# A change to a kernel

A Trainium2 kernel in raw Bass. Each change is traced through the code before it is run; then its result is given, and at the end why.

## The inputs

From the reference program:

~~~python
D_MODEL = 1024
BATCH = 1
SEQ = 256
DEPTH = 1
EPS = 1e-5
HYENA_WIDTH = D_MODEL // 2
SHORT_CONV = 3
FILTER_EMB_DIM = 17
FILTER_BANDS = (FILTER_EMB_DIM - 1) // 2
FILTER_HIDDEN = 64
DECAY_TARGET = 1e-2
FAST_DECAY_PCT = 0.3
SLOW_DECAY_PCT = 1.5
ATTN_HEADS = 4
ATTN_HEAD_DIM = 64
ATTN_V_DIM = 2 * ATTN_HEAD_DIM
ATTN_WIDTH = ATTN_HEADS * ATTN_V_DIM
Q_BLOCK = 128
N_BRANCHES = 2
IN_COLS = 3 * HYENA_WIDTH + 3 * ATTN_WIDTH + N_BRANCHES * D_MODEL
N_EXPERTS = 32
TOP_K = 4
D_EXPERT = D_MODEL
SWIGLU_LIMIT = 7.0
SWIGLU_ALPHA = 1.702
EXPERT_BLOCK = 256
kernel_name = "hybrid_hyena_diffattn_moe_adaln"
~~~

The reference program's inputs, by name, type and shape:

~~~text
x: float32 [1, 256, 1024]
c: float32 [1, 1024]
w_ada: float32 [1, 1024, 6144]
b_ada: float32 [1, 6144]
norm_mix_g: float32 [1, 1024]
w_in: float32 [1, 1024, 5120]
b_in: float32 [1, 5120]
hy_conv_w: float32 [1, 3, 1536]
hy_conv_b: float32 [1, 1536]
filt_w1: float32 [1, 17, 64]
filt_b1: float32 [1, 64]
filt_w2: float32 [1, 64, 64]
filt_b2: float32 [1, 64]
filt_w3: float32 [1, 64, 64]
filt_b3: float32 [1, 64]
filt_w4: float32 [1, 64, 1024]
filt_freq: float32 [1, 64]
hy_d_skip: float32 [1, 512]
lambda_qk: float32 [1, 4, 64]
attn_subln_g: float32 [1, 128]
w_hy_out: float32 [1, 512, 1024]
w_attn_out: float32 [1, 512, 1024]
w_mix_out: float32 [1, 1024, 1024]
norm_ffn_g: float32 [1, 1024]
w_router: float32 [1, 1024, 32]
b_router: float32 [1, 32]
w_gate_up: float32 [1, 32, 1024, 2048]
b_gate_up: float32 [1, 32, 2048]
w_down: float32 [1, 32, 1024, 1024]
b_down: float32 [1, 32, 1024]
final_norm_g: float32 [1024]
~~~

## The kernel

This version passes the check below. Parts that the changes do not touch are left out, as marked.

~~~python
import math
from contextlib import ExitStack
import concourse.bass as bass
from concourse import mybir
F32 = mybir.dt.float32
I32 = mybir.dt.int32
ALU = mybir.AluOpType
ACT = mybir.ActivationFunctionType
AX = mybir.AxisListType
P = 128
D = 1024
L = 256
TT = L // P
KD = D // P
HW = 512
CT = HW // P
HEADS = 4
E = 32
TOPK = 4
FE = 1024
SLOTS = 64
ITEMS = 48
EXTRA = ITEMS - E
EPS = 1e-5
LAM_INIT = 0.2
SLOPES = [2.0 ** (-8.0 * (h + 1) / HEADS) for h in range(HEADS)]
TWO_PI = 2.0 * math.pi
TAB = {}
# ... lines 29 to 33 left out
TABW = _at
def host_tables():
    import numpy as np
    t = np.arange(L)
    f = np.arange(L)
    ang = 2.0 * np.pi * np.outer(t, f) / (2 * L)
    dft = np.concatenate([np.cos(ang), np.sin(ang)], axis=1)
    dft[:, L] = np.cos(np.pi * t)
    wt = np.full(2 * L, 2.0)
    wt[0] = wt[L] = 1.0
    inv = (dft * wt[None, :] / (2 * L)).T
    tl = np.linspace(0.0, 1.0, L, dtype=np.float32)[:, None]
    w = (np.float32(2.0 * math.pi) * np.arange(L, dtype=np.float32)[:, None] / np.float32(L)).astype(np.float32)
    fr = np.linspace(1e-4, 7, 8, dtype=np.float32)[None, :]
    z = np.concatenate([tl, np.cos(fr * w), -np.sin(fr * w)], axis=1)
    deltas = np.linspace(math.log(1e-2) / 1.5, math.log(1e-2) / 0.3, HW, dtype=np.float32)
    decay = np.exp(-tl * np.abs(deltas))
    back = decay.copy()
    back[0] = 0.0
    tab = np.zeros((P, TABW), np.float32)
    put = lambda n, v: tab.__setitem__((slice(None), slice(TAB[n][0], TAB[n][0] + TAB[n][1])), v)
    r = np.arange(P)
    put("ident", np.eye(P))
    put("tri", (r[:, None] < r[None, :]).astype(np.float32))
    put("iota", r[None, :])
    put("ones", 1.0)
    put("lane", r[:, None])
    put("lane32", r[:, None] % E)
    put("erev", E - np.arange(E)[None, :])
    put("odd", 1 + 2 * np.arange(8)[None, :])
    put("quad", (r[:, None] % E == np.arange(E)[None, :]).astype(np.float32))
    put("item", np.arange(ITEMS)[None, :])
    dist = np.abs(np.arange(L)[:, None] - np.arange(L)[None, :]).reshape(TT, P, L)
    put("dist", dist.transpose(1, 0, 2).reshape(P, TT * L))
    c = lambda a: np.ascontiguousarray(a, np.float32)
    return {"t_small": tab, "t_dft": c(dft), "t_inv": c(inv), "t_z": c(z.T),
            "t_decay": c(np.stack([decay, back]))}
def build(nc, a, out):
    with ExitStack() as ctx:
        regions = {}
        top = [0]
        def region(name, words):
            regions[name] = (top[0], words)
            top[0] += words
        for name, words in (
                ("ring", 24576), ("dft", 1024), ("inv", 1024), ("qm", 2048), ("ur", 12 * 258), ("uc", 3072),
                ("kf", 2560), ("x", 2048), ("adr", 1536), ("on", 512), ("xn", 2048), ("ht", 2048),
                ("kt", 1024), ("ve", 1024), ("sc", 1024), ("at", 512), ("ab", 512),
# ... lines 82 to 85 left out
        arena = ctx.enter_context(nc.sbuf_tensor("arena", [P, top[0]], F32))
        table_i = ctx.enter_context(nc.sbuf_tensor("table_i", [1, 64], I32))
        ps = ctx.enter_context(nc.psum_tensor("ps", [P, 8, 512], F32))
        def at(name, off=0, words=None):
            o, w = regions[name]
            words = w - off if words is None else words
            assert off + words <= w, name
            return arena[:, o + off:o + off + words]
        def tab(name):
            o, w = TAB[name]
            return at("tab", o, w)
        def span(name, off, words):
            o = regions[name][0] + off
            return arena[:, o:o + words]
        ident, tri, iota, ones, lane = tab("ident"), tab("tri"), tab("iota"), tab("ones"), tab("lane32")
        dist = tab("dist").rearrange("p (q k) -> p q k", q=TT)
        ring = [at("ring", 4096 * s, 4096) for s in range(6)]
        NJ, NC = 4, 2
        gu_a = ring[:NJ]
        gu_b = [span("dft", 0, 4096), span("ur", 4096, 4096), span("ur", 0, 4096), span("x", 0, 4096)]
        dn_row = ring[NJ:NJ + NC]
        last_row = [at("ring", 2048 * c, 2048) for c in range(4)]
        fgB = at("ring", 4096 * 2, D)
        junk = at("ring", 4096 * 3, 2048)
        y = b_down = span("prm", 0, D)
        x = at("x").rearrange("p (t d) -> p t d", t=TT)
        xn = at("xn").rearrange("p (t d) -> p t d", t=TT)
        gate_hy = at("xn").rearrange("p (c t) -> p c t", c=KD)
        hT = at("ht").rearrange("p (k t) -> p k t", k=KD)
        uraw = at("ur").rearrange("p (c t) -> p c t", c=12)
        Y = at("ur", 0, 2048).rearrange("p (f c) -> p f c", f=4)
# ... lines 117 to 120 left out
        y_hyT, y_atT = x0T, x1T
        gate_at = [ucv[:, 8 + i, :] if i < 4 else at("ur", 2048 + 256 * (i - 4), 256) for i in range(KD)]
        w4 = at("ur", 0, 1024)
        kplus = at("ur", 1024, 1024).rearrange("p (t c) -> p t c", t=TT)
# ... lines 125 to 151 left out
        def tiny(words):
            o = tiny_at[0]
            tiny_at[0] += words
            return at("tiny", o, words)
# ... lines 156 to 167 left out
        M = tiny(64).rearrange("p (t e) -> p t e", t=TT)
        G = tiny(64).rearrange("p (t e) -> p t e", t=TT)
# ... lines 170 to 180 left out
        GT = at("at", 0, 256)
# ... lines 182 to 195 left out
        C_C, C_BHY, C_BQ, C_BK, C_BG, C_W, C_CB, C_DS, C_SG, C_F = 0, 8, 20, 24, 28, 44, 80, 92, 96, 97
        def col(c, p0=0, p1=P):
            return prmT[p0:p1, c:c + 1]
        def sem(name):
            return ctx.enter_context(nc.semaphore(name))
        names = """tab_in x_in prm_in filt_in decay_in dft_in inv_in ada_in lam_in bv_in br_in wr_in gain_in
# ... lines 202 to 206 left out
            u_ps u_sb v_sb vT_rdy vt_ps vt_sb V_ps Y_rdy yT_ps yhy_rdy lam_a lam_e
            s_ps s_sb negm_rdy exp_done a_rdy aT_ps aT_sb o_ps o_sq on_rdy oT_ps oT_sb
            rb_ps rb_sb pj_ps pj_sb gat_rdy mix_ps x1_rdy x2_rdy x1_sq rs_rdy xs_rdy x1T_ps bc_sb
            x1T_dve x1T_act part_ps part_sb log_ps top_rdy top_exp m_rdy rank_ps cnt_ps cnt_sb ex_ps g_all gt_ps gt_sb tables h2_rdy
            gu_used dn_used tr_done sc_done ga_done pt_done
            g_rdy sig_rdy act_rdy actT_rdy y_rdy ga_sb pt_sb sel_rdy wt_rdy mask_rdy
            sc_tile fin_sq fin_rdy dve_step act_step dve_loop pool_step""".split()
        S = {n: sem(n) for n in names}
        s_front = [sem(f"front_in{j}") for j in range(6)]
        s_gua = [sem(f"gate_up_a_in{j}") for j in range(NJ)]
        s_gub = [sem(f"gate_up_b_in{j}") for j in range(NJ)]
        s_dn = [sem(f"down_in{c}") for c in range(NC)]
        pj_bank = (0, 1, 4, 5)
        class Steps:
            def __init__(self, eng, s, base=0):
                self.eng, self.s, self.base, self.n = eng, s, base, 0
            def __call__(self, ins):
                ins.then_inc(self.s, 1)
                self.n += 1
                self.eng.wait_ge(self.s, self.base + self.n)
            def start(self, ins):
                ins.then_inc(self.s, 1)
                self.n += 1
        def sig(eng, ins, name, value):
            ins.then_inc(S[name], 1)
            eng.wait_ge(S[name], value)
# ... lines 233 to 242 left out
        def block_source(b):
            kind, i, j = b
            if kind == "ada":
                return w_ada[0, 256 * j:256 * (j + 1), 2048 * i:2048 * (i + 1)].rearrange("(k p) n -> p k n", p=P)
            if kind == "in":
                return w_in[0, :, 512 * i:512 * (i + 1)].rearrange("(k p) n -> p k n", p=P)
            if kind == "hy":
                return a["w_hy_out"][0].rearrange("(k p) n -> p k n", p=P)
            if kind == "att":
                return a["w_attn_out"][0].rearrange("(k p) n -> p k n", p=P)
            return a["w_mix_out"][0, 512 * i:512 * (i + 1), :].rearrange("(k p) n -> p k n", p=P)
        def block_view(b):
            kind = b[0]
            k = {"ada": 2, "in": 8, "hy": 4, "att": 4, "mix": 4}[kind]
            return ring[where[b] % 6].rearrange("p (k n) -> p k n", k=k)
        w_gu, w_dn = a["w_gate_up"], a["w_down"]
        block = ctx.enter_context(nc.Block())
        @block.sync
        def _(sp):
            def wait_used(b):
                kind, i, j = b
                if kind == "ada":
                    sp.wait_ge(S["ada_used"], 4 * i + j + 1)
                elif kind == "in":
                    sp.wait_ge(S["u_ps"], 2 * i + 2)
                elif kind == "mix":
                    sp.wait_ge(S["mix_ps"], i + 3)
                else:
                    sp.wait_ge(S["pj_ps"], KD)
            sp.dma_start(at("tab"), a["t_small"]).then_inc(S["tab_in"], 16)
            sp.wait_ge(S["prm_zero"], 1)
            rows = lambda v: v.rearrange("(r n) -> r n", n=P)
            pieces = [(C_C, 8, rows(a["c"][0])), (C_BHY, 20, rows(a["b_in"][0, 0:2560])),
                      (C_BG, 16, rows(a["b_in"][0, 3072:5120])),
                      (C_W, 36, a["hy_conv_w"][0].rearrange("j (r n) -> (j r) n", n=P)), (C_CB, 12, rows(a["hy_conv_b"][0])),
                      (C_DS, 4, rows(a["hy_d_skip"][0])), (C_SG, 1, a["attn_subln_g"])]
            for r0, n, src in pieces:
                sp.dma_start(prm[r0:r0 + n, :], src).then_inc(S["prm_in"], 16)
            for r, name in ((C_F, "filt_b1"), (C_F + 1, "filt_b2"), (C_F + 2, "filt_b3"), (C_F + 3, "filt_freq")):
                sp.dma_start(prm[r:r + 1, 0:64], a[name]).then_inc(S["prm_in"], 16)
            for n, b in enumerate(blocks):
                if n >= 6:
                    wait_used(blocks[n - 6])
                sp.dma_start(block_view(b), block_source(b)).then_inc(s_front[n % 6], 16)
                if n == 0:
                    sp.dma_start(decay, a["t_decay"].rearrange("s (t p) c -> p s t c", p=P)).then_inc(S["decay_in"], 16)
                elif n == 2:
                    sp.dma_start(dft, a["t_dft"].rearrange("(t p) f -> p t f", p=P)).then_inc(S["dft_in"], 16)
            def gate_up(dst, landed, expert, j):
                src = w_gu[expert, j] if isinstance(expert, int) else w_gu[bass.ds(expert, 1), j]\
                    .rearrange("o p n -> p (o n)")
                sp.dma_start(dst, src).then_inc(landed, 16)
            def down(c, expert):
                src = w_dn[expert, c] if isinstance(expert, int) else w_dn[bass.ds(expert, 1), c]\
                    .rearrange("o p n -> p (o n)")
                sp.dma_start(dn_row[c], src).then_inc(s_dn[c], 16)
            last_use = {n % 6: n for n in range(len(blocks))}
            for f in sorted(range(6), key=lambda s: last_use[s]):
                if blocks[last_use[f]] == ("mix", 0, 0):
                    sp.wait_ge(S["s_ps"], 2 * HEADS)
                    gate_up(gu_b[0], s_gub[0], 1, 0)
                    sp.wait_ge(S["pj_sb"], KD)
                    gate_up(gu_b[1], s_gub[1], 1, 1)
                    sp.dma_start(b_down[0:E, :], a["b_down"][0]).then_inc(S["bd_in"], 16)
                wait_used(blocks[last_use[f]])
                if f < NJ:
                    gate_up(gu_a[f], s_gua[f], 0, f)
                else:
                    down(f - NJ, 0)
            sp.wait_ge(S["mix_ps"], 4)
            gate_up(gu_b[2], s_gub[2], 1, 2)
            sp.wait_ge(S["res_ps"], 1)
            sp.wait_ge(S["xs_rdy"], TT)
            sp.wait_ge(S["bc_sb"], 8)
            gate_up(gu_b[3], s_gub[3], 1, 3)
            def pair_of(p, e_a, e_prev, e_b):
                for j in range(NJ):
                    sp.wait_ge(S["gu_used"], p * 8 + (j - 7))
                    gate_up(gu_a[j], s_gua[j], e_a, j)
                for c in range(NC):
                    sp.wait_ge(S["dn_used"], p * 4 + (c - 3))
                    down(c, e_prev)
                for j in range(NJ):
                    sp.wait_ge(S["gu_used"], p * 8 + (j - 3))
                    gate_up(gu_b[j], s_gub[j], e_b, j)
                for c in range(NC):
                    sp.wait_ge(S["dn_used"], p * 4 + (c - 1))
                    down(c, e_a)
            def expert_of(index):
                return sp.value_load(table_i[0:1, bass.ds(index, 1)], min_val=0, max_val=E - 1)
            pair_of(1, 2, 1, 3)
            sp.wait_ge(S["tables"], 2)
            n_pairs = sp.value_load(table_i[0:1, 48:49], min_val=E // 2, max_val=ITEMS // 2)
            with sp.Fori(2, n_pairs) as p:
                pair_of(p, expert_of(p * 2), expert_of(p * 2 - 1), expert_of(p * 2 + 1))
            q = sp.value_load(table_i[0:1, 49:50], min_val=E // 2 - 1, max_val=ITEMS // 2 - 1)
            e_b = expert_of(q * 2 + 1)
            sp.wait_ge(S["gu_used"], q * 8 + 4)
            for c in range(4):
                sp.dma_start(last_row[c], w_dn[bass.ds(e_b, 1), c // 2, :, 2048 * (c % 2):2048 * (c % 2 + 1)]
                             .rearrange("o p n -> p (o n)")).then_inc(s_gua[c], 16)
            sp.dma_start(fgB, a["final_norm_g"][:].partition_broadcast(P)).then_inc(S["fg_in"], 16)
            for t in range(TT):
                for h in range(2):
                    sp.wait_ge(S["fin_rdy"], 2 * t + h + 1)
                    sp.dma_start(out[0, t * P:(t + 1) * P, 512 * h:512 * (h + 1)], fin[:, t, 512 * h:512 * (h + 1)])\
                        .then_inc(S["out_done"], 16)
            sp.wait_ge(S["out_done"], 16 * TT * 2)
        @block.gpsimd
        def _(pool):
# ... lines 353 to 365 left out
        def _(pe):
            mm = pe.matmul
            def bank(b, n=512, o=0):
                return ps[:, b, o:o + n]
            def front_in(b):
                n = where[b]
                pe.wait_ge(s_front[n % 6], 16 * (n // 6 + 1))
                return block_view(b)
# ... lines 374 to 382 left out
            def ada_first(b, js):
                for j in js:
                    w = front_in(("ada", 0, j))
                    for kk in range(2):
                        k = 2 * j + kk
                        for q in range(4):
                            last = mm(ps[32 * q:32 * q + 32, b, :], cs[:, k, :], w[:, kk, q * 512:(q + 1) * 512],
                                      start=(k == 0), stop=(k == KD - 1))
                    last.then_inc(S["ada_used"], 1)
            def ada_pair(g, b, pair):
                pe.wait_ge(S["weighted"], 2 * (g - 1) + pair + 1)
                w = block_view(("ada", g, 2 * pair))
                for q in range(4):
                    last = mm(ps[32 * q:32 * q + 32, b, :], ones[:, 0:32], w[:, 0, q * 512:(q + 1) * 512],
                              start=(pair == 0), stop=(pair == 1))
                last.then_inc(S["ada_used"], 2)
            def ada_cols(g, b):
                for j in range(4):
                    last = pe.transpose(bank(b, 128, j * 128), adr[g][:, j * P:(j + 1) * P], ident)
                return last
            def rows_turned(ks):
                for k in ks:
                    for t in range(TT):
                        last = pe.transpose(bank(k // 2, 128, (k % 2) * 256 + t * 128), xn[:, t, k * P:(k + 1) * P],
                                            ident)
                return last
# ... lines 409 to 422 left out
            def spectrum(b, f0, taps):
                for t in range(TT):
                    last = mm(bank(b), dft[:, t, f0:f0 + P], taps[:, t, :], start=(t == 0), stop=(t == TT - 1))
                return last
# ... lines 427 to 439 left out
            def unit(n):
                blk, half = n // 2, n % 2
                w = front_in(("in", blk, 0))
                if n >= 3:
# ... lines 444 to 446 left out
                    else:
                        pe.wait_ge(S["u_sb"], m + 1 if m < 10 else m - 1)
                b = n % 3
                if blk == 5:
# ... lines 451 to 492 left out
            def scores(j):
                t, h = j // HEADS, j % HEADS
                if j >= 2:
                    pe.wait_ge(S["s_sb"], j - 1)
                for c in range(2):
                    last = mm(bank(4 + j % 2, 256, c * 256), qm[:, h, c, t * P:(t + 1) * P], kT[:, h, :],
                              start=True, stop=True)
                last.then_inc(S["s_ps"], 1)
            def weights_T(j):
                pe.wait_ge(S["a_rdy"], j + 1)
                if j >= 2:
                    pe.wait_ge(S["aT_sb"], j - 1)
                for k in range(TT):
                    last = pe.transpose(bank(3, 128, (j % 2) * 256 + k * 128), ab[j % 2][:, k * P:(k + 1) * P], ident)
                last.then_inc(S["aT_ps"], 1)
            def values(j):
                t, h = j // HEADS, j % HEADS
                pe.wait_ge(S["aT_sb"], j + 1)
                for k in range(TT):
                    last = mm(bank(6 + t, 128, h * 128), aT[j % 2][:, k, :], ve[:, k, h * P:(h + 1) * P],
                              start=(k == 0), stop=(k == TT - 1))
                last.then_inc(S["o_ps"], 1)
# ... lines 515 to 555 left out
            def heads_turned(t):
                pe.wait_ge(S["on_rdy"], t + 1)
                for h in range(HEADS):
                    last = pe.transpose(bank(3, 128, h * 128), on[:, h * P:(h + 1) * P], ident)
                last.then_inc(S["oT_ps"], 1)
            def project(i, src, w, o):
                for k in range(CT):
                    last = mm(bank(pj_bank[i % 4], 256, o), w[:, k, i * P:(i + 1) * P], src[:, k, :],
                              start=(k == 0), stop=(k == CT - 1))
                return last
# ... lines 566 to 581 left out
            def mixed(t, h, k):
                return mm(bank(2 * t + h), merged[:, k, t * P:(t + 1) * P], mix[k // 4][:, k % 4, h * 512:(h + 1) * 512],
                          start=(k == 0), stop=(k == KD - 1))
# ... lines 585 to 593 left out
            def residual_turned(b, t, half):
                for kk in range(4):
                    k = 4 * half + kk
                    last = pe.transpose(bank(b, 128, kk * 128), x[:, t, k * P:(k + 1) * P], ident)
                return last
# ... lines 599 to 607 left out
            def router_parts(t):
                for kk in range(2):
                    for q in range(4):
                        last = mm(ps[32 * q:32 * q + 32, 4, 0:P], wr_scaled[:, 2 * q + kk, :],
                                  hT[:, 2 * q + kk, t * P:(t + 1) * P], start=(kk == 0), stop=(kk == 1))
                last.then_inc(S["part_ps"], 1)
            def router_sum(t):
                pe.wait_ge(S["part_sb"], t + 1)
                return mm(bank(5, E, E * t), part[:, t * P:(t + 1) * P], tab("quad"), start=True, stop=True)
# ... lines 617 to 640 left out
            def gather(p):
                pe.wait_ge(S["sel_rdy"], p + 1)
                for half in range(2):
                    b = 7 - half
                    for kk in range(4):
                        k = 4 * half + kk
                        for t in range(TT):
                            last = mm(bank(b, 128, kk * 128), xn[:, t, k * P:(k + 1) * P], Sel[:, t, :],
                                      start=(t == 0), stop=(t == TT - 1))
                    last.then_inc(S["ga_done"], 1)
            def gate_up(p, s):
                for h in range(2):
                    for b in range(2):
                        mm(ps[64 * h:64 * h + 64, 4 + b, :], mask[E * b:E * b + E, s, :],
                           sel_bias[E * b:E * b + E, h * 512:(h + 1) * 512], start=True, stop=False)
                for j in range(NJ):
                    w, landed = (gu_b[j], s_gub[j]) if s else (gu_a[j], s_gua[j])
                    pe.wait_ge(landed, p * 16 + 16)
                    for kk in range(2):
                        k = 2 * j + kk
                        for b in range(2):
                            for h in range(2):
                                o = kk * 2048 + b * 1024 + h * 512
                                last = mm(ps[64 * h:64 * h + 64, 4 + b, :], hTp[:, k, s * 64:(s + 1) * 64],
                                          w[:, o:o + 512], start=False, stop=(k == KD - 1))
                    last.then_inc(S["gu_used"], 1)
            def act_transpose():
                for j in range(4):
                    last = pe.transpose(bank(7, 128, j * 128), act_o[:, j * P:(j + 1) * P], ident)
                last.then_inc(S["tr_done"], 1)
            def down(landed, rows, count):
                n = KD // len(rows)
                for c in range(len(rows)):
                    pe.wait_ge(landed[c], count)
                    for qq in range(n):
                        q = n * c + qq
                        lhs = actT[:, q % 4, (q // 4) * 64:(q // 4) * 64 + 64]
                        for h in range(2):
                            last = mm(ps[64 * h:64 * h + 64, 6, :], lhs,
                                      rows[c][:, qq * D + h * 512:qq * D + (h + 1) * 512],
                                      start=(q == 0), stop=(q == 7))
                    if q % 4 == 3:
                        last.then_inc(S["dn_used"], 1)
            def scatter(stop):
                for t in range(TT):
                    for h in range(2):
                        last = mm(bank(2 * t + h), Pw[:, t, :], y[:, h * 512:(h + 1) * 512],
                                  start=False, stop=stop, skip_group_check=True)
                    if stop and t < TT - 1:
                        last.then_inc(S["sc_tile"], 1)
                last.then_inc(S["sc_done"], 1)
            def place_weights():
                for t in range(TT):
                    last = pe.transpose(bank(7, 128, t * 128), Wt[:, t, :], ident)
                last.then_inc(S["pt_done"], 1)
# ... lines 696 to 701 left out
            pe.wait_ge(S["ga_sb"], 2)
            gate_up(0, 0)
            pe.wait_ge(S["g_all"], TOPK)
            for t in range(TT):
# ... lines 706 to 714 left out
            act_transpose()
            gate_up(0, 1)
            pe.wait_ge(S["actT_rdy"], 1)
            down(s_dn, dn_row, 16)
            pe.wait_ge(S["act_rdy"], 2)
            act_transpose()
# ... lines 721 to 723 left out
            pe.wait_ge(S["tables"], 2)
            n_pairs = pe.value_load(table_i[0:1, 48:49], min_val=E // 2, max_val=ITEMS // 2)
            with pe.Fori(1, n_pairs) as p:
                pe.wait_ge(S["y_rdy"], p * 2 - 1)
                pe.wait_ge(S["pt_sb"], p)
                gather(p)
                pe.wait_ge(S["mask_rdy"], p + 1)
                pe.wait_ge(S["ga_sb"], p * 2 + 2)
                gate_up(p, 0)
                pe.wait_ge(S["actT_rdy"], p * 2)
                down(s_dn, dn_row, p * 32)
                pe.wait_ge(S["act_rdy"], p * 2 + 1)
                act_transpose()
                gate_up(p, 1)
                pe.wait_ge(S["y_rdy"], p * 2)
                scatter(False)
                pe.wait_ge(S["actT_rdy"], p * 2 + 1)
                down(s_dn, dn_row, p * 32 + 16)
                pe.wait_ge(S["act_rdy"], p * 2 + 2)
                act_transpose()
                pe.wait_ge(S["actT_rdy"], p * 2 + 2)
                pe.wait_ge(S["wt_rdy"], p + 1)
                place_weights()
            last_pair = pe.value_load(table_i[0:1, 49:50], min_val=E // 2 - 1, max_val=ITEMS // 2 - 1)
            pe.wait_ge(S["y_rdy"], last_pair * 2 + 1)
            down(s_gua, last_row, n_pairs * 16 + 16)
            pe.wait_ge(S["y_rdy"], n_pairs * 2)
            pe.wait_ge(S["pt_sb"], n_pairs)
            scatter(True)
        @block.scalar
        def _(act):
            A = nc.scalar.activation
            step = Steps(act, S["act_step"])
            for dst, name in ((zT[0:17, :], a["t_z"]), (w1[0:17, :], a["filt_w1"][0]), (w2[0:64, :], a["filt_w2"][0]),
                              (w3[0:64, :], a["filt_w3"][0]), (w4[0:64, :], a["filt_w4"][0])):
# ... lines 759 to 769 left out
            def bias_rows(g):
                for q in range(4):
                    o = g * 2048 + q * 512
                    act.dma_start(adr[g][32 * q:32 * q + 32, :], a["b_ada"][0, o:o + 512].partition_broadcast(32))\
                        .then_inc(S["ada_in"], 16)
            act.wait_ge(S["prmT_sb"], 1)
            sig(act, A(at("cs", 0, 8), prmT[:, C_C:C_C + 8], ACT.Sigmoid), "sig_c", 1)
            def sine(n):
                act.wait_ge(S[f"ang_{n}"], 1)
                A(hid[0:64, :], ang[0:64, :], ACT.Sin).then_inc(S[f"hid_{n}"], 1)
# ... lines 780 to 830 left out
            def every_partition(dst, g, q):
                for r in range(4):
                    last = A(dst[32 * r:32 * r + 32, :], adr[g][32 * q:32 * q + 32, :], ACT.Copy)
                last.then_inc(S["bc_sb"], 1)
# ... lines 835 to 837 left out
            for j in range(2 * HEADS):
# ... lines 839 to 854 left out
                if j in (4, 7):
                    t = j // 4 - (j == 4)
                    act.wait_ge(S["o_ps"], 4 if j == 4 else 8)
                    if t:
                        act.wait_ge(S["on_rdy"], t)
# ... lines 860 to 872 left out
            def row_squares(t):
                act.wait_ge(S["x1_rdy"], 2 * t + 2)
                A(xn[:, t, :], x[:, t, :], ACT.Square, accum_out=ss[:, t:t + 1]).then_inc(S["x1_sq"], 1)
            def rows_over_norm(t):
                act.wait_ge(S["rs_rdy"], t + 1)
                A(xn[:, t, :], x[:, t, :], ACT.Copy, scale=rs[:, t:t + 1]).then_inc(S["xs_rdy"], 1)
            def part_copy(t):
                act.wait_ge(S["part_ps"], t + 1)
                A(part[:, t * P:(t + 1) * P], ps[:, 4, 0:P], ACT.Copy).then_inc(S["part_sb"], 1)
# ... lines 882 to 891 left out
            def sigmoid(i):
                act.wait_ge(S["g_rdy"], i + 1)
                A(s_sb, g_sb, ACT.Sigmoid, scale=1.702).then_inc(S["sig_rdy"], 1)
            def act_copy(i):
                act.wait_ge(S["tr_done"], i + 1)
                A(actT.rearrange("p j s -> p (j s)"), ps[:, 7, :], ACT.Copy).then_inc(S["actT_rdy"], 1)
# ... lines 898 to 910 left out
            for t in range(TT):
                if t < TT - 1:
                    act.wait_ge(S["sc_tile"], t + 1)
                else:
                    act.wait_ge(S["sc_done"], n_pairs)
                for h in range(2):
                    A(junk[:, 512 * (2 * t + h):512 * (2 * t + h + 1)], ps[:, 2 * t + h, :], ACT.Square,
                      accum_out=ss4[:, 2 * t + h:2 * t + h + 1]).then_inc(S["fin_sq"], 1)
        @block.vector
        def _(v):
            V = nc.vector
            step = Steps(v, S["dve_step"])
            def rstd(dst, src, n, done=None):
                w = dst.shape[1]
                m, t = nwt[:, 0:w], nwt[:, 4:4 + w]
# ... lines 926 to 936 left out
            sig(v, V.tensor_copy(prmT, ps[:, 3, 0:128]), "prmT_sb", 1)
            def angle(n, src):
                step(V.tensor_scalar(ang[0:64, :], src, col(C_F + n - 1, 0, 64), col(C_F + 3, 0, 64), ALU.add, ALU.mult))
                magic = 1.5 * 2.0 ** 23
                step(V.tensor_scalar(turns[0:64, :], ang[0:64, :], 1.0 / TWO_PI, magic, ALU.mult, ALU.add))
                step(V.tensor_scalar(turns[0:64, :], turns[0:64, :], -magic, None, ALU.add))
                for part in (6.28125, 0.0019350051879882812, 3.019915981956753e-07):
                    step(V.scalar_tensor_tensor(ang[0:64, :], turns[0:64, :], -part, ang[0:64, :], ALU.mult, ALU.add))
                pi = 3.1415925
                V.tensor_scalar(ang[0:64, :], ang[0:64, :], pi, -pi, ALU.min, ALU.max).then_inc(S[f"ang_{n}"], 1)
# ... lines 947 to 977 left out
            def ada_rows(g, b, gains):
                v.wait_ge(S["ada_used"], 4 * g + 4)
                v.wait_ge(S["gain_in" if g == 0 else "ada_in"], 16 * 8)
                sig(v, V.tensor_tensor(adr[g], ps[:, b, :], adr[g], ALU.add), f"ada{g}_sb", 1)
                if gains is not None:
                    r = slice(gains, gains + 64)
                    v.wait_ge(S["gain_in"], 16 * 8)
                    sig(v, V.scalar_tensor_tensor(adr[g][r, :], adr[g][r, :], 1.0, gain[r, :], ALU.add, ALU.mult),
                        f"ada{g}_sb", 2)
            def ada_columns(g, b):
                v.wait_ge(S["mc_ps"], g + 1)
                src = ps[:, b, :].rearrange("p (j q r) -> p q j r", j=4, q=4)[:, :, :, 0]
                sig(v, V.tensor_copy(modc[:, g, :, :], src), "mc_sb", g + 1)
            def modulated(shift, scale):
                for k in range(KD // 2):
                    last = V.tensor_scalar(hT[:, k, :], ps[:, k // 2, (k % 2) * 256:(k % 2) * 256 + 256],
                                           scale(k), shift(k), ALU.mult, ALU.add)
                return last
# ... lines 996 to 1068 left out
            def logits(j):
                t, h = j // HEADS, j % HEADS
                s = sc[j % 2]
                v.wait_ge(S["s_ps"], j + 1)
                d = dist[:, t, :].unsqueeze(1).to_broadcast([P, 2, L])
                sig(v, V.scalar_tensor_tensor(s, d, -8.0 * SLOPES[h], ps[:, 4 + j % 2, :].rearrange("p (c k) -> p c k", c=2),
                                              ALU.mult, ALU.add), "s_sb", j + 1)
                m = negm[:, 2 * (j % 2):2 * (j % 2) + 2]
                step(V.tensor_reduce(m, s, AX.X, ALU.max))
                V.tensor_scalar(m, m, -0.125, None, ALU.mult).then_inc(S["negm_rdy"], 1)
            def difference(j):
                s, o = sc[j % 2], 2 * (j % 2)
                v.wait_ge(S["exp_done"], j + 1)
                step(V.reciprocal(rinv[:, o:o + 2], sums[:, o:o + 2]))
                step(V.tensor_tensor(rlam[:, j % 2:j % 2 + 1], rinv[:, o + 1:o + 2], lamcol, ALU.mult))
                step(V.tensor_scalar(s[:, 1, :], s[:, 1, :], rlam[:, j % 2:j % 2 + 1], None, ALU.mult))
                if j >= 2:
                    v.wait_ge(S["aT_ps"], j - 1)
                sig(v, V.scalar_tensor_tensor(ab[j % 2], s[:, 0, :], rinv[:, o:o + 1], s[:, 1, :], ALU.mult, ALU.add),
                    "a_rdy", j + 1)
            def turned(j):
                v.wait_ge(S["aT_ps"], j + 1)
                if j >= 2:
                    v.wait_ge(S["o_ps"], j - 1)
                V.tensor_copy(aT[j % 2].rearrange("p k q -> p (k q)"), ps[:, 3, (j % 2) * 256:(j % 2) * 256 + 256])\
                    .then_inc(S["aT_sb"], 1)
            def head_norm(t):
                v.wait_ge(S["o_sq"], t + 1)
                step(V.tensor_reduce(oss, at("bv").rearrange("p (h e) -> p h e", h=HEADS), AX.X, ALU.add))
                rstd(ors, oss, P)
                if t:
                    v.wait_ge(S["oT_ps"], t)
                V.tensor_tensor(on.rearrange("p (h e) -> p h e", h=HEADS),
                                ps[:, 6 + t, :].rearrange("p (h e) -> p h e", h=HEADS),
                                ors.unsqueeze(2).to_broadcast([P, HEADS, P]), ALU.mult).then_inc(S["on_rdy"], 1)
            def head_turned(t):
                v.wait_ge(S["oT_ps"], t + 1)
                V.tensor_scalar(y_atT[:, :, t * P:(t + 1) * P], ps[:, 3, :].rearrange("p (h q) -> p h q", h=HEADS),
                                col(C_SG), 1.0 - LAM_INIT, ALU.mult, ALU.mult).then_inc(S["oT_sb"], 1)
# ... lines 1108 to 1127 left out
            for t in range(TT):
                for h in range(2):
                    v.wait_ge(S["mix_ps"], 1 if t == 0 else 2 + 2 * h)
                    step(V.tensor_tensor(flat[0], ps[:, 2 * t + h, :], gate1B[:, 512 * h:512 * (h + 1)], ALU.mult))
                    xs = x[:, t, 512 * h:512 * (h + 1)]
# ... lines 1133 to 1145 left out
            for k in range(TOPK):
                step(V.tensor_reduce(topv[:, k, :], log, AX.X, ALU.max))
                for t in range(TT):
                    ins = V.scalar_tensor_tensor(wrk[:, t, :], log[:, t, :], topv[:, k, t:t + 1], tab("erev"),
                                                 ALU.is_ge, ALU.mult)
                    step.start(ins) if t == 0 else step(ins)
                step(V.tensor_reduce(km, wrk, AX.X, ALU.max))
                step(V.tensor_tensor(oh[:, k, :, :], wrk, km.unsqueeze(2).to_broadcast([P, TT, E]), ALU.is_equal))
# ... lines 1154 to 1160 left out
            for t in range(TT):
                for e in range(2):
                    last = V.tensor_scalar(Sel[:, t, e * SLOTS:(e + 1) * SLOTS], iota[:, 0:SLOTS],
                                           rank[:, t, e:e + 1], M[:, t, e:e + 1], ALU.is_equal, ALU.mult)
                    if (t, e) == (TT - 1, 1):
                        v.wait_ge(S["dve_step"], step.n)
                        last.then_inc(S["sel_rdy"], 1)
                    else:
                        step.start(last)
            def rows_of(p):
                src = ohI[:, bass.ds(p * 2, 2)] if not isinstance(p, int) else ohI[:, 2 * p:2 * p + 2]
                V.tensor_copy(mask, src.unsqueeze(2).to_broadcast([P, 2, SLOTS])).then_inc(S["mask_rdy"], 1)
            rows_of(0)
            def blocks_beyond(dst, cnt, tmp, signal=None):
                step(V.tensor_scalar(dst, cnt, 64.0, None, ALU.is_gt))
                for n, edge in enumerate((128.0, 192.0)):
                    step(V.tensor_scalar(tmp, cnt, edge, None, ALU.is_gt))
                    ins = V.tensor_tensor(dst, dst, tmp, ALU.add)
                    sig(v, ins, signal, n + 1) if signal else step(ins)
            v.wait_ge(S["cnt_ps"], 1)
            blocks_beyond(cntT2[0:E, :], ps[0:E, 4, 128:256], cntT[0:E, :], "cnt_sb")
            blocks_beyond(nov, ps[:, 4, 0:32], tmpe)
            def positions():
                step(V.tensor_tensor(inc, exc[:, 0:E], nov, ALU.add))
                step(V.tensor_tensor(tmpe, exc[:, 0:E], tab("item")[:, 0:E], ALU.subtract))
                step(V.tensor_scalar(tmpe, tmpe, 31.0, None, ALU.add))
                wide = lambda c: c.unsqueeze(1).to_broadcast([P, TT, E])
                step(V.tensor_scalar(wrk, rank, 64.0, None, ALU.is_ge))
                step(V.tensor_tensor(wrk, wrk, wide(tmpe), ALU.mult))
                step(V.tensor_tensor(wrk, wrk, wide(tab("item")[:, 0:E]), ALU.add))
                step(V.scalar_tensor_tensor(wrk2, wrk, 64.0, rank, ALU.mult, ALU.add))
                for k in range(TOPK):
                    step(V.tensor_tensor(pos_k[:, k, :, :], oh[:, k, :, :], wrk2, ALU.mult))
                step(V.tensor_reduce(pk, pos_k, AX.X, ALU.add))
            def activate(i, st):
                v.wait_ge(S["gu_used"], i * 4 + 4)
                sig(v, V.tensor_scalar(g_sb, ps[:, 4, :], 7.0, None, ALU.min), "g_rdy", i + 1)
                st(V.tensor_scalar(u_sb, ps[:, 5, :], 7.0, -7.0, ALU.min, ALU.max))
                st(V.scalar_tensor_tensor(t_sb, u_sb, 1.0, g_sb, ALU.add, ALU.mult))
                v.wait_ge(S["sig_rdy"], i + 1)
                V.tensor_tensor(act_o, t_sb, s_sb, ALU.mult).then_inc(S["act_rdy"], 1)
            def select(st):
                for k in range(TOPK):
                    for t in range(TT):
                        s = pk[:, k, t:t + 1]
                        if k == 0:
                            ins = V.tensor_scalar(Sel[:, t, :], iota, s, None, ALU.is_equal)
                        else:
                            ins = V.scalar_tensor_tensor(Sel[:, t, :], iota, s, Sel[:, t, :], ALU.is_equal, ALU.add)
                        if k == TOPK - 1 and t == TT - 1:
                            ins.then_inc(S["sel_rdy"], 1)
                        else:
                            st(ins)
            def weigh(st):
                for k in range(TOPK):
                    for t in range(TT):
                        dst = Wt if k == 0 else Wtmp
                        st(V.tensor_scalar(dst[:, t, :], iota, pk[:, k, t:t + 1], gk[:, k, t:t + 1],
                                           ALU.is_equal, ALU.mult))
                    if k == TOPK - 1:
                        V.tensor_tensor(Wt, Wt, Wtmp, ALU.add).then_inc(S["wt_rdy"], 1)
                    elif k:
                        st(V.tensor_tensor(Wt, Wt, Wtmp, ALU.add))
            def advance(st):
                st(V.tensor_scalar(pk, pk, -128.0, None, ALU.add))
            def y_copy(i, s):
                v.wait_ge(S["dn_used"], i * 2 + 2)
                for h in range(2):
                    last = V.tensor_tensor(y[64 * s:64 * s + 64, 512 * h:512 * (h + 1)], ps[64 * h:64 * h + 64, 6, :],
                                           gate2B[64 * h:64 * h + 64, 512 * h:512 * (h + 1)], ALU.mult)
                last.then_inc(S["y_rdy"], 1)
            def gathered(p):
                for half in range(2):
                    v.wait_ge(S["ga_done"], p * 2 + (half + 1))
                    if half and isinstance(p, int):
                        v.wait_ge(S["ex_ps"], 1)
                        step(V.tensor_copy(exc, ps[:, 5, 384:432]))
                    V.tensor_copy(hTp[:, 4 * half:4 * half + 4, :].rearrange("p k s -> p (k s)"), ps[:, 7 - half, :])\
                        .then_inc(S["ga_sb"], 1)
            def placed(p):
                v.wait_ge(S["pt_done"], p + 1)
                V.tensor_copy(Pw.rearrange("p t q -> p (t q)"), ps[:, 7, 0:256]).then_inc(S["pt_sb"], 1)
# ... lines 1243 to 1250 left out
            for k in range(TOPK):
                g2 = gk[:, k, :].unsqueeze(2).to_broadcast([P, TT, E])
                if k == 0:
                    sig(v, V.tensor_tensor(G, oh[:, 0, :, :], g2, ALU.mult), "g_all", 1)
                else:
                    step(V.tensor_tensor(wrk, oh[:, k, :, :], g2, ALU.mult))
                    sig(v, V.tensor_tensor(G, G, wrk, ALU.add), "g_all", k + 1)
# ... lines 1258 to 1264 left out
            step(V.tensor_reduce(pairs_f[:, 0:1], tmpe[:, 0:8], AX.X, ALU.add))
            step(V.tensor_scalar(pairs_f[:, 0:1], pairs_f[:, 0:1], float(E // 2), None, ALU.add))
            sig(v, V.tensor_copy(table_i[0:1, 0:ITEMS], ef[0:1, :]), "tables", 1)
            for n in range(1, 3):
                step(V.tensor_scalar(pairs_f[:, n:n + 1], pairs_f[:, 0:1], -float(n), None, ALU.add))
            sig(v, V.tensor_copy(table_i[0:1, 48:51], pairs_f[0:1, 0:3]), "tables", 2)
            v.wait_ge(S["bc_sb"], 8)
            v.wait_ge(S["bd_in"], 16)
            sig(v, V.tensor_tensor(b_down[0:E, :], b_down[0:E, :], gate2B[0:E, :], ALU.mult), "bd_sb", 1)
            activate(0, step)
            weigh(step)
            advance(step)
            v.wait_ge(S["sel_rdy"], 1)
            select(step)
            activate(1, step)
            y_copy(0, 0)
            rows_of(1)
            placed(0)
            v.wait_ge(S["tables"], 2)
            n_pairs = v.value_load(table_i[0:1, 48:49], min_val=E // 2, max_val=ITEMS // 2)
            PER = 2 * 2 + (TOPK * TT + TOPK - 2) + 1 + (TOPK * TT - 1)
            with v.Fori(1, n_pairs) as p:
                st = Steps(v, S["dve_loop"], p * PER - PER)
                gathered(p)
                activate(p * 2, st)
                y_copy(p * 2 - 1, 1)
                v.wait_ge(S["pt_done"], p)
                weigh(st)
                v.wait_ge(S["wt_rdy"], p + 1)
                advance(st)
                v.wait_ge(S["ga_done"], p * 2 + 2)
                select(st)
                activate(p * 2 + 1, st)
                v.wait_ge(S["sc_done"], p)
                y_copy(p * 2, 0)
                rows_of(p + 1)
                placed(p)
                assert st.n == PER, (st.n, PER)
            y_copy(n_pairs * 2 - 1, 1)
            v.wait_ge(S["fg_in"], 16)
            for t in range(TT):
                v.wait_ge(S["fin_sq"], 2 * t + 2)
# ... lines 1307 to 1311 left out
def kernel(**inputs):
    import numpy as np
    import concourse.bacc as bacc
    from concourse.bass_utils import run_bass_kernel_spmd
    nc = bacc.Bacc("TRN2", target_bir_lowering=False, num_devices=1, dynamic_dma_scratch_size=1024)
    arrays, aps = {}, {}
    for name, value in list(inputs.items()) + list(host_tables().items()):
        v = np.asarray(value)
        if name == "w_gate_up":
            v = v[0].reshape(E, 4, 2, P, 2 * FE).transpose(0, 1, 3, 2, 4).reshape(E, 4, P, 4 * FE)
        elif name == "w_down":
            v = v[0].reshape(E, 2, 4, P, D).transpose(0, 1, 3, 2, 4).reshape(E, 2, P, 4 * D)
        v = np.ascontiguousarray(v)
        arrays["in_" + name] = v
        aps[name] = nc.dram_tensor("in_" + name, v.shape, mybir.dt.from_np(v.dtype), kind="ExternalInput").ap()
    out = nc.dram_tensor("out_0", (1, L, D), F32, kind="ExternalOutput").ap()
    build(nc, aps, out)
    r = run_bass_kernel_spmd(nc, [arrays], core_ids=[0])
    return r.results[0]["out_0"]
~~~

## The check

Each version is built for the chip and then run in the instruction-level simulator with its race detector on. The run must end, and the outputs must be finite and agree with the reference within bounds. A version can fail by a data race, a semaphore race, a deadlock, NaN or inf, wrong values, a read of memory that it has not written, or a refusal by the build. The simulator fills memory that was never written with NaN and refuses most reads of bytes that still belong to an earlier tile.

## Change 1, to the kernel above

~~~diff
--- before.py
+++ after.py
@@ -101,7 +101,8 @@
         dist = tab("dist").rearrange("p (q k) -> p q k", q=TT)
         ring = [at("ring", 4096 * s, 4096) for s in range(6)]
         NJ, NC = 4, 2
-        gu_a = ring[:NJ]
+        NA = 2
+        gu_a = [at("ring", 8192 * j, 8192) for j in range(NA)]
         gu_b = [span("dft", 0, 4096), span("ur", 4096, 4096), span("ur", 0, 4096), span("x", 0, 4096)]
         dn_row = ring[NJ:NJ + NC]
         last_row = [at("ring", 2048 * c, 2048) for c in range(4)]
@@ -213,8 +214,9 @@
             sc_tile fin_sq fin_rdy dve_step act_step dve_loop pool_step""".split()
         S = {n: sem(n) for n in names}
         s_front = [sem(f"front_in{j}") for j in range(6)]
-        s_gua = [sem(f"gate_up_a_in{j}") for j in range(NJ)]
+        s_gua = [sem(f"gate_up_a_in{j}") for j in range(4)]
         s_gub = [sem(f"gate_up_b_in{j}") for j in range(NJ)]
+        s_last = [sem(f"last_down_in{c}") for c in range(4)]
         s_dn = [sem(f"down_in{c}") for c in range(NC)]
         pj_bank = (0, 1, 4, 5)
         class Steps:
@@ -289,13 +291,20 @@
                 elif n == 2:
                     sp.dma_start(dft, a["t_dft"].rearrange("(t p) f -> p t f", p=P)).then_inc(S["dft_in"], 16)
             def gate_up(dst, landed, expert, j):
-                src = w_gu[expert, j] if isinstance(expert, int) else w_gu[bass.ds(expert, 1), j]\
+                src = w_gu[expert, :, 4096 * j:4096 * (j + 1)] if isinstance(expert, int) else \
+                    w_gu[bass.ds(expert, 1), :, 4096 * j:4096 * (j + 1)]\
                     .rearrange("o p n -> p (o n)")
                 sp.dma_start(dst, src).then_inc(landed, 16)
+            def gate_up_half(expert, j):
+                o = 8192 * j
+                src = w_gu[expert, :, o:o + 8192] if isinstance(expert, int) else \
+                    w_gu[bass.ds(expert, 1), :, o:o + 8192].rearrange("o p n -> p (o n)")
+                sp.dma_start(gu_a[j], src).then_inc(s_gua[j], 16)
             def down(c, expert):
                 src = w_dn[expert, c] if isinstance(expert, int) else w_dn[bass.ds(expert, 1), c]\
                     .rearrange("o p n -> p (o n)")
                 sp.dma_start(dn_row[c], src).then_inc(s_dn[c], 16)
+            freed = set()
             last_use = {n % 6: n for n in range(len(blocks))}
             for f in sorted(range(6), key=lambda s: last_use[s]):
                 if blocks[last_use[f]] == ("mix", 0, 0):
@@ -305,10 +314,12 @@
                     gate_up(gu_b[1], s_gub[1], 1, 1)
                     sp.dma_start(b_down[0:E, :], a["b_down"][0]).then_inc(S["bd_in"], 16)
                 wait_used(blocks[last_use[f]])
-                if f < NJ:
-                    gate_up(gu_a[f], s_gua[f], 0, f)
+                if f < 4:
+                    freed.add(f)
+                    if f ^ 1 in freed:
+                        gate_up_half(0, f // 2)
                 else:
-                    down(f - NJ, 0)
+                    down(f - 4, 0)
             sp.wait_ge(S["mix_ps"], 4)
             gate_up(gu_b[2], s_gub[2], 1, 2)
             sp.wait_ge(S["res_ps"], 1)
@@ -316,14 +327,14 @@
             sp.wait_ge(S["bc_sb"], 8)
             gate_up(gu_b[3], s_gub[3], 1, 3)
             def pair_of(p, e_a, e_prev, e_b):
-                for j in range(NJ):
-                    sp.wait_ge(S["gu_used"], p * 8 + (j - 7))
-                    gate_up(gu_a[j], s_gua[j], e_a, j)
+                for j in range(NA):
+                    sp.wait_ge(S["gu_used"], p * 6 + (j - 5))
+                    gate_up_half(e_a, j)
                 for c in range(NC):
                     sp.wait_ge(S["dn_used"], p * 4 + (c - 3))
                     down(c, e_prev)
                 for j in range(NJ):
-                    sp.wait_ge(S["gu_used"], p * 8 + (j - 3))
+                    sp.wait_ge(S["gu_used"], p * 6 + (j - 3))
                     gate_up(gu_b[j], s_gub[j], e_b, j)
                 for c in range(NC):
                     sp.wait_ge(S["dn_used"], p * 4 + (c - 1))
@@ -337,10 +348,10 @@
                 pair_of(p, expert_of(p * 2), expert_of(p * 2 - 1), expert_of(p * 2 + 1))
             q = sp.value_load(table_i[0:1, 49:50], min_val=E // 2 - 1, max_val=ITEMS // 2 - 1)
             e_b = expert_of(q * 2 + 1)
-            sp.wait_ge(S["gu_used"], q * 8 + 4)
+            sp.wait_ge(S["gu_used"], q * 6 + 2)
             for c in range(4):
                 sp.dma_start(last_row[c], w_dn[bass.ds(e_b, 1), c // 2, :, 2048 * (c % 2):2048 * (c % 2 + 1)]
-                             .rearrange("o p n -> p (o n)")).then_inc(s_gua[c], 16)
+                             .rearrange("o p n -> p (o n)")).then_inc(s_last[c], 16)
             sp.dma_start(fgB, a["final_norm_g"][:].partition_broadcast(P)).then_inc(S["fg_in"], 16)
             for t in range(TT):
                 for h in range(2):
@@ -653,11 +664,12 @@
                     for b in range(2):
                         mm(ps[64 * h:64 * h + 64, 4 + b, :], mask[E * b:E * b + E, s, :],
                            sel_bias[E * b:E * b + E, h * 512:(h + 1) * 512], start=True, stop=False)
-                for j in range(NJ):
+                n = KD // (NJ if s else NA)
+                for j in range(NJ if s else NA):
                     w, landed = (gu_b[j], s_gub[j]) if s else (gu_a[j], s_gua[j])
                     pe.wait_ge(landed, p * 16 + 16)
-                    for kk in range(2):
-                        k = 2 * j + kk
+                    for kk in range(n):
+                        k = n * j + kk
                         for b in range(2):
                             for h in range(2):
                                 o = kk * 2048 + b * 1024 + h * 512
@@ -746,7 +758,7 @@
                 place_weights()
             last_pair = pe.value_load(table_i[0:1, 49:50], min_val=E // 2 - 1, max_val=ITEMS // 2 - 1)
             pe.wait_ge(S["y_rdy"], last_pair * 2 + 1)
-            down(s_gua, last_row, n_pairs * 16 + 16)
+            down(s_last, last_row, 16)
             pe.wait_ge(S["y_rdy"], n_pairs * 2)
             pe.wait_ge(S["pt_sb"], n_pairs)
             scatter(True)
@@ -1192,8 +1204,8 @@
                 for k in range(TOPK):
                     step(V.tensor_tensor(pos_k[:, k, :, :], oh[:, k, :, :], wrk2, ALU.mult))
                 step(V.tensor_reduce(pk, pos_k, AX.X, ALU.add))
-            def activate(i, st):
-                v.wait_ge(S["gu_used"], i * 4 + 4)
+            def activate(i, used, st):
+                v.wait_ge(S["gu_used"], used)
                 sig(v, V.tensor_scalar(g_sb, ps[:, 4, :], 7.0, None, ALU.min), "g_rdy", i + 1)
                 st(V.tensor_scalar(u_sb, ps[:, 5, :], 7.0, -7.0, ALU.min, ALU.max))
                 st(V.scalar_tensor_tensor(t_sb, u_sb, 1.0, g_sb, ALU.add, ALU.mult))
@@ -1271,12 +1283,12 @@
             v.wait_ge(S["bc_sb"], 8)
             v.wait_ge(S["bd_in"], 16)
             sig(v, V.tensor_tensor(b_down[0:E, :], b_down[0:E, :], gate2B[0:E, :], ALU.mult), "bd_sb", 1)
-            activate(0, step)
+            activate(0, 2, step)
             weigh(step)
             advance(step)
             v.wait_ge(S["sel_rdy"], 1)
             select(step)
-            activate(1, step)
+            activate(1, 6, step)
             y_copy(0, 0)
             rows_of(1)
             placed(0)
@@ -1286,7 +1298,7 @@
             with v.Fori(1, n_pairs) as p:
                 st = Steps(v, S["dve_loop"], p * PER - PER)
                 gathered(p)
-                activate(p * 2, st)
+                activate(p * 2, p * 6 + 2, st)
                 y_copy(p * 2 - 1, 1)
                 v.wait_ge(S["pt_done"], p)
                 weigh(st)
@@ -1294,7 +1306,7 @@
                 advance(st)
                 v.wait_ge(S["ga_done"], p * 2 + 2)
                 select(st)
-                activate(p * 2 + 1, st)
+                activate(p * 2 + 1, p * 6 + 6, st)
                 v.wait_ge(S["sc_done"], p)
                 y_copy(p * 2, 0)
                 rows_of(p + 1)
@@ -1318,7 +1330,7 @@
     for name, value in list(inputs.items()) + list(host_tables().items()):
         v = np.asarray(value)
         if name == "w_gate_up":
-            v = v[0].reshape(E, 4, 2, P, 2 * FE).transpose(0, 1, 3, 2, 4).reshape(E, 4, P, 4 * FE)
+            v = v[0].reshape(E, KD, P, 2 * FE).transpose(0, 2, 1, 3).reshape(E, P, KD * 2 * FE)
         elif name == "w_down":
             v = v[0].reshape(E, 2, 4, P, D).transpose(0, 1, 3, 2, 4).reshape(E, 2, P, 4 * D)
         v = np.ascontiguousarray(v)
~~~

### Trace

1. The hunks, in order.
   - `NA = 2`; `gu_a` becomes two views of 8192 words over ring words 0..16383.
   - Semaphores: `s_gua` keeps four, and `s_last` adds four.
   - SP `gate_up` slices a [E, P, 16384] tensor. `gate_up_half` is new and writes `gu_a[j]`, raising `s_gua[j]`. The set `freed` is new.
   - The SP preload of expert 0 goes by slot pair.
   - `pair_of` waits use stride 6 for `gu_used`.
   - The tail waits for `q * 6 + 2` and signals `s_last`.
   - PE `gate_up` runs two or four trips, and the last `down` waits on `s_last` at 16.
   - DVE `activate` takes the `used` count, at five places (definition and four calls).
   - The host layout of `w_gate_up` changes.

2. Memory of the views. `gu_a[0]` is ring words 0..8191, which are slots 0 and 1; `gu_a[1]` is 8192..16383, slots 2 and 3. `dn_row = ring[NJ:NJ + NC]` still has `NJ` = 4, so it is 16384..24575. The region has 24576 words, and no word is added to the arena. The new views do not overlap `dn_row`.

3. Host layout against the slices. The reshape to (E, 8, 128, 2048) and transpose (0, 2, 1, 3) give [E, p, k, n], with column k*2048 + n for weight row k*128 + p. SP `gate_up` with j = 3 takes 12288..16383, which is k = 6 and 7. `gate_up_half` with j = 1 takes 8192..16383, k = 4..7. PE for s = 0 has `n = KD // NA` = 4; at j = 1, kk = 3 it has k = 7 and o from 6144, inside 8192. For s = 1, n = 2 and k = 2j + kk as before. Each k is visited once, and `stop=(k == KD - 1)` falls on the last trip of both forms. Values agree.

4. Are the new DMA patterns legal? Destination is [128, 8192] fp32 and source is `w_gu[bass.ds(expert, 1), :, o:o + 8192]`, shape [1, 128, 8192], rearranged to [128, 8192]; the int form drops the first axis directly. The contiguous run is 32 KiB per partition, under the 64 KiB run length that the Trainium skill's DMA page names as troublesome, and descriptor counts per engine are tiny. The source partition pitch is 64 KiB. The tail's `last_row` source already slices the same three-axis form. Nothing illegal appears.

5. Semaphore supply. The visible names total about 90, with five left-out lines of names between them. At a dozen or so per line that makes about 150, plus 6 + 4 + 4 + 2 arrays and 4 new ones, near 170. The skill's overview gives 256 per core. There is ample room, so the unused `s_gua[2]` and `s_gua[3]` cost nothing.

6. Preload of expert 0. Could a half be written while its other slot is in use? For each f, `wait_used(blocks[last_use[f]])` runs before `freed.add(f)`, and the DMA is issued only when `f ^ 1 in freed`. In Python `^` binds before `in`, so this tests the partner slot. Both waits have therefore passed on SP whatever the order of slots; `block_view` DMAs into those slots landed before PE used them. All four f values occur once, so exactly two halves go out, j = 0 and j = 1. Each gives `s_gua[j]` 16, which PE awaits as `p * 16 + 16` at p = 0. Against the old code loads only move later, and no SP wait was added or moved. Does a gated load hold back anything SP waits for next? The next waits are `mix_ps` 4, `res_ps`, `xs_rdy` and `bc_sb`, which come from stages before PE's `gate_up(0, 0)`, as far as printed.

7. `gu_used` per pair. PE raises it 2 times for s = 0 and 4 for s = 1, so 6 per pair. Use of `gu_a[j]` in pair p completes at 6p + j + 1, of `gu_b[j]` at 6p + 3 + j.
   - Pair 1: SP waits 1, 2 for the halves and 3, 4, 5, 6 for `gu_b`. The pair 0 uses end at 1, 2 and 3..6. Equal.
   - Pair 10: SP waits 55, 56 and 57..60. Pair 9 ends at 55, 56 and 57..60. Equal.
   - Last pair q = n_pairs - 1: the tail waits for 6q + 2, the end of both halves' use.

   One engine raises `gu_used` in matmul order, and the skill's TensorE page states that matmuls complete in program order, so no other increment can satisfy these waits.

8. Landing counts. Pair p's half adds 16 to `s_gua[j]`, giving 16(p+1). The DMA for p + 1 is issued after `gu_used` shows that PE passed its wait for pair p, so two transfers never share the semaphore in flight. The skill's warning about filled counts does not bite. `gu_b` stays the same with its own guard.

9. DVE waits. `activate(0, 2, step)` reads banks 4 and 5 after both halves, `activate(1, 6, step)` after all six. In the loop `p * 6 + 2` and `p * 6 + 6` match step 7: p = 1 gives 8 and 12, p = 12 gives 74 and 78. Could PE refill the banks under these reads? PE enters `gate_up(p, 1)` only after `act_rdy` 2p + 1 (1 for p = 0, before `act_transpose()`), and DVE raises that after reading both banks. The next pair's `gate_up` comes after `act_rdy` 2p + 2. The number of `st` calls in `activate` stays two, so `PER` still holds. `rows_of(p + 1)` writes `mask` after the 6p + 6 wait, when its readers are done; `gathered` overwrites `hTp` behind the same wait.

10. Tail buffers. `last_row` covers ring 0..8191, which is `gu_a[0]`; `fgB` is 8192..9215 and `junk` 12288..14335, both in `gu_a[1]`. The wait for 6q + 2 covers both halves, and only after it are the four row DMAs and `fgB` issued. ACT writes `junk` only after `sc_tile` or `sc_done` from the last `scatter(True)`. PE reads `last_row` behind `s_last[c]` ≥ 16, each raised by exactly one DMA. The old target `n_pairs * 16 + 16` on `s_gua` would no longer be needed, and no printed reader of it remains.

11. Deadlock check over the loop. At pair p, SP's half waits need PE's `gate_up(p-1, 0)`; `down(c, e_prev)` needs `dn_used` 4p - 3 and 4p - 2, raised by PE's first `down` for expert a of pair p-1. PE reaches that with operands already loaded, then uses `gu_b` and frees it for 6p - 3 onwards. In pair 1 the sequence 1, 2, then `dn_used` 1, 2, then 3..6, then `dn_used` 3, 4 follows PE's own order. No loop of waits forms.

12. Unseen lines. The GpSimd body and some ACT, PE and DVE lines are left out; whether any waits on `gu_used` is not shown, and the verdict rests on the printed ones.

13. Weighing. Every count derived from six uses per pair matches its wait, the layout matches on both sides, and pairing of slots has both guards. The riskiest new access is the first `gate_up_half` over two ring slots, closed by `freed.add(f)` after `wait_used` with the test `f ^ 1 in freed`; next is the tail's overwrite, closed by `sp.wait_ge(S["gu_used"], q * 6 + 2)`. The forecast is that the version passes.

Verdict before the run: it passes the check (chance of passing: 92 in 100).

### Result

The version passed the check. It also gave the right result on a Trainium2 chip.

## Why change 1 passed

A near version deadlocked:

~~~text
DeadlockException: Deadlock detected!
simulate(): machine quiescent with 47 timeline(s) still parked — deadlock:
  core 0 I-1507: parked on SemWait { wait: SyncWait { sync_type: semaphore, id: 239, ant_name: Some("gate_up_a_in2"), wait_mode: sem_ge_reg, wait_value: None, wait_reg: Some("PE_tmp_1494") }, receive_overhead_ns: 29 }
  core 0 I-1782: parked on SemWait { wait: SyncWait { sync_type: semaphore, id: 224, ant_name: Some("sc_tile"), wait_mode: sem_ge_imm, wait_value: Some(1), wait_reg: None }, receive_overhead_ns: 8 }
[cut]
~~~

From that version to this one:

~~~diff
--- before.py
+++ after.py
@@ -217,4 +217,5 @@
         s_gua = [sem(f"gate_up_a_in{j}") for j in range(4)]
         s_gub = [sem(f"gate_up_b_in{j}") for j in range(NJ)]
+        s_last = [sem(f"last_down_in{c}") for c in range(4)]
         s_dn = [sem(f"down_in{c}") for c in range(NC)]
         pj_bank = (0, 1, 4, 5)
@@ -351,5 +352,5 @@
             for c in range(4):
                 sp.dma_start(last_row[c], w_dn[bass.ds(e_b, 1), c // 2, :, 2048 * (c % 2):2048 * (c % 2 + 1)]
-                             .rearrange("o p n -> p (o n)")).then_inc(s_gua[c], 16)
+                             .rearrange("o p n -> p (o n)")).then_inc(s_last[c], 16)
             sp.dma_start(fgB, a["final_norm_g"][:].partition_broadcast(P)).then_inc(S["fg_in"], 16)
             for t in range(TT):
@@ -758,5 +759,5 @@
             last_pair = pe.value_load(table_i[0:1, 49:50], min_val=E // 2 - 1, max_val=ITEMS // 2 - 1)
             pe.wait_ge(S["y_rdy"], last_pair * 2 + 1)
-            down(s_gua, last_row, n_pairs * 16 + 16)
+            down(s_last, last_row, 16)
             pe.wait_ge(S["y_rdy"], n_pairs * 2)
             pe.wait_ge(S["pt_sb"], n_pairs)
~~~

The easiest place to break was the tail hand-over of `last_row`. With `NA = 2`, the printed loads signal only `s_gua[0]` and `s_gua[1]` once per pair. `s_gua[2]` and `s_gua[3]` no longer get a count per pair, yet the last `down` still walks four rows.

In the near version the four row loads signalled `s_gua[c]`, and PE waited for `n_pairs * 16 + 16`. For c = 0 and 1 that holds: n_pairs halves and one row load. For c = 2 and 3 the only increment is the row load's 16, while the target is at least 272, since `min_val=E // 2` gives 16 pairs. The message shows this: I-1507 is parked on `gate_up_a_in2` with a PE register as wait value. PE had passed c = 0 and c = 1. `scatter(True)` was never reached, so I-1782, waiting for `sc_tile` at 1, parked too.

Here each `s_last[c]` starts at 0, gets one `.then_inc(s_last[c], 16)` and is awaited by `down(s_last, last_row, 16)`. The deciding rule comes from the code's own counts: a `wait_ge` needs enough increments on that semaphore. The load itself is held back by `sp.wait_ge(S["gu_used"], q * 6 + 2)`, the end of both halves' last use. The passing run and the chip result agree with this.

The trace in hindsight. Step 10 decided it: `s_last[c]` at 16 is "raised by exactly one DMA". It did not say that the old target would hang on index 2, and step 13 ranked other accesses as riskier.

Step 5 is false in "There is ample room": the message gives `sc_tile` id 224 and `gate_up_a_in2` id 239, exactly their spacing in creation order. On that order `s_dn[1]` has 246 in the near version and likely 250 with `s_last`, near the skill's 256. Its "near 170" was a guess at left-out names. The result settles that the semaphores fit.

In step 9, the `act_rdy` wait for pair 0 rests on left-out lines. Step 12's doubt about unseen waits on `gu_used` is settled by the run. The other counts recompute correctly. Step 11 is false about PE's order: PE runs `gate_up(0, 1)`, which raises `gu_used` 3..6, before the first `down`, which raises `dn_used` 1 and 2, and it raises `dn_used` 3 and 4 only after `gate_up(1, 0)`. No cycle follows, because SP issues pair 1's halves and the `down` rows of expert 1 before it waits for `dn_used` 3.

To carry over. When a change reduces how many buffers signal an array of semaphores, recount every later wait that borrows that array with a running total, index by index, the code after the loop included.
